# A change to a kernel

A Trainium2 kernel in raw Bass. Each change is traced through the code before it is run; then its result is given, and at the end why.

## The inputs

From the reference program:

~~~python
D_MODEL = 1024
BATCH = 1
SEQ = 256
DEPTH = 2
FOURIER_WIDTH = D_MODEL // 2
FOURIER_GROUPS = 4
CONV_WIDTH = D_MODEL // 2
CONV_KERNEL = 31
HEAD_DIM = 64
N_Q_HEADS = D_MODEL // HEAD_DIM
N_KV_HEADS = N_Q_HEADS // 4
WINDOW = 128
BLOCK = 128
ROPE_THETA = 10000.0
N_EXPERTS = 16
EXPERT_FF = D_MODEL
CAPACITY_FACTOR = 2
EPS = 1e-6
N_EVEN = (DEPTH + 1) // 2
N_ODD = DEPTH // 2
F32 = jnp.float32
DEPTH_2 = 1
GRID_W = 64
CTX_LEN = 256
N_MIX_GROUPS = 4
D_GROUP = D_MODEL // N_MIX_GROUPS
D_MIX = N_MIX_GROUPS * D_GROUP
A_HEADS = 4
A_QK = 32
A_V = D_GROUP // A_HEADS
Q_BLOCK = 128
ROPE_BASE = 10000.0
B_HEADS = 4
B_DIM = D_GROUP // B_HEADS
WIN_R = 8
WIN_C = 16
POOL_SIZES = (2, 4, 8, 16)
POOL_CH = D_GROUP // len(POOL_SIZES)
HY_CH = D_GROUP
HY_ORDER = 2
HY_SHORT = 3
HY_BANDS = 16
HY_EMB = 1 + 2 * HY_BANDS
HY_HIDDEN = 64
HY_SIN_FREQ = 1.0
HY_MIN_DECAY = math.log(1e-2) / 1.5
HY_MAX_DECAY = math.log(1e-2) / 0.3
N_EXPERT_GROUPS = 4
TOPK_GROUPS = 1
TOP_K = 2
def setup_inputs(seed=0):
    out = dict(first_inputs(seed))
    for name, value in second_inputs(seed + 1).items():
        if name != "x":
            out[name + "_2"] = value
    return out
def setup_inputs(seed=0):
    import zlib
    import numpy as np
    out = dict(_drawn_inputs(seed))
    spreads = {}
    factors = {'mix_norm_g': 8.0,
     'ffn_norm_g': 3.786,
     'conv_b': 3.47,
     'conv_ln_g': 8.0,
     'conv_ln_b': 8.0,
     'attn_sink': 8.0,
     'router_b': 8.0,
     'b_rpb_2': 34.04,
     'a_lambda_2': 3.678,
     'pool_scale_2': 2.865}
    for name, (base, spread) in spreads.items():
        noise = np.random.default_rng([zlib.crc32(name.encode()), seed]).standard_normal(out[name].shape)
        drawn = base * np.exp(spread * noise) if base else spread * noise
        out[name] = jnp.asarray(drawn.astype(out[name].dtype))
    for name, factor in factors.items():
        out[name] = (out[name] * factor).astype(out[name].dtype)
    return out
~~~

## The kernel

This version passes the check below. Parts that the changes do not touch are left out, as marked.

~~~python
import math
from contextlib import ExitStack
import numpy as np
import concourse.bass as bass
from concourse import mybir
F32 = mybir.dt.float32
I32 = mybir.dt.int32
U32 = mybir.dt.uint32
ALU = mybir.AluOpType
ACT = mybir.ActivationFunctionType
X = mybir.AxisListType.X
P = 128
D = 1024
KD = D // P
SEQ = 256
NT = SEQ // P
EPS = 1e-6
HALF = D // 2
TAPS = 31
PAD = TAPS // 2
GROUPS = HALF // P
E = 16
# ... lines 23 to 63 left out
BESIDE = (P_MOE_A, P_ADA_2,)
HT_BEFORE = (0, 4, 6, 10, 12, 16, 18)
ROOTS_BEFORE = (0, 1, 2, 4, 5, 7, 9, 11)
GAIN = {1: 3, 2: 4, 3: 5, 4: 6, 6: 7, 5: 8}
GATE_ROW = {0: 1, 2: 2, 4: 3, 5: 4}
ORDER = (*range(14), 15, 16, 14, 17)
COLUMNED = tuple(g for g in ORDER if g % 3 != 2)
def shape_constants():
    p = np.arange(P)
    t = np.arange(SEQ)
    c = {}
    c["ident"] = np.eye(P)
    c["iota"] = np.tile(t, (P, 1))
    c["pidx"] = p[:, None] + P * np.arange(NT)[None]
    sel = np.zeros((P, 2, 3))
    wide = np.zeros((P, 2, 2, P))
    for kk in range(2):
        for n in range(2):
            for cond in range(3):
                sel[32 * (2 * kk + n) + cond, n, cond] = 1
                if cond < 2:
                    wide[32 * (2 * kk + n) + cond, cond, n] = 1
    c["sel"] = sel.reshape(P, -1)
# ... lines 87 to 92 stand in the diff
    c["inv_freq"] = np.tile(10000.0 ** (-np.arange(0, HD, 2) / HD), (P, 1))
    return {k: np.ascontiguousarray(v, np.float32) for k, v in c.items()}
def tiles(a, n=P):
    return a.reshape(-1, n, a.shape[-1]).transpose(1, 0, 2).reshape(n, -1)
def fourier_constants():
    g = np.arange(P)
    t = np.arange(SEQ)
    chan = 2 * np.pi * np.outer(g, g) / P
    time = 2 * np.pi * np.outer(t, t) / SEQ
    s = 1 / math.sqrt(P * SEQ)
    c = {"chan": np.concatenate([np.cos(chan), np.sin(chan)], 1),
         "time_cos": tiles(np.cos(time) * s), "time_sin": tiles(-np.sin(time) * s)}
    return {k: np.ascontiguousarray(v, np.float32) for k, v in c.items()}
def attention_constants():
    q = np.arange(SEQ)
    far = np.abs(q[:, None] - q[None]) > 128
    return {"window": np.ascontiguousarray(tiles(np.where(far, NEG, 0.0)), np.float32)}
def filter_constants():
    t = np.arange(SEQ)
    tn = t / (SEQ - 1)
    ang = 2 * np.pi / SEQ * np.outer(t, np.linspace(1e-4, 15, 16))
    z = np.zeros((P, SEQ))
# ... lines 115 to 122 left out
def mixing_constants():
    q = np.arange(SEQ)
# ... lines 125 to 127 left out
    inv = 10000.0 ** (-np.arange(8) / 8)
# ... lines 129 to 144 left out
def build(nc, A, WHERE):
    with ExitStack() as ctx:
# ... lines 147 to 149 left out
        def S(name):
            if name not in sems:
                sems[name] = ctx.enter_context(nc.semaphore(name))
            return sems[name]
        def then(eng, ins, name):
            made[name] = made.get(name, 0) + 1
            ins.then_inc(S(name), 1)
            eng.wait_ge(S(name), made[name])
# ... lines 158 to 163 left out
        ps = ctx.enter_context(nc.psum_tensor("ps", [P, 8, 512], F32))
# ... lines 165 to 167 left out
        hT = sb("hT", [P, KD, SEQ])
# ... lines 169 to 181 left out
        router_gain = sb("router_gain", [P, KD, E])[:, :, :]
        router_shift = sb("router_shift", [P, KD, E])[:, :, :]
        shift_sum = sb("shift_sum", [P, E])[:, :]
        shift_logit = sb("shift_logit", [P, E])[:, :]
        most_logit = small[:, 8:10]
        W = 18400
        work = sb("work", [P, W])
        class Area:
            def __init__(self, at=0):
                self.at = at
            def __call__(self, *shape, dt=F32):
                n = math.prod(shape)
                v = work[:, self.at:self.at + n]
                self.at += n
                assert self.at <= W, self.at
                if dt is not F32:
                    v = v.bitcast(dt)
                names = [f"d{i}" for i in range(len(shape))]
                if len(shape) == 1:
                    return v
                return v.rearrange(f"p ({' '.join(names)}) -> p {' '.join(names)}",
                                   **{n: s for n, s in zip(names, shape)})
        def C(name):
            return const[:, at("const", name)]
        def col(name, i):
            a = at("cols", name).start + i
            return cols[:, a:a + 1]
# ... lines 209 to 214 stand in the diff
        deal = C("deal").rearrange("p (f m) -> p f m", f=4)
        vector_cols = cols[:, at("cols", "ada_b").start:at("cols", "norm_g").stop]
        eps, tables = small[:, 16:17], iter(range(40, 64))
        ss, inv, rstd, root = small[:, 0:2], small[:, 2:4], small[:, 4:6], small[:, 6:8]
        def beside(n):
            return any(n0 <= n < n0 + 2 for n0 in BESIDE)
        def ring_at(n):
            return n - sum(min(max(n - n0, 0), 2) for n0 in BESIDE)
        def beside_ring(n):
            n0 = max(n0 for n0 in BESIDE if n0 <= n)
            return aside[n0][:, PIECE * (n - n0):PIECE * (n - n0 + 1)]
        def slot(n):
            return beside_ring(n) if beside(n) else ring[:, ring_at(n) % SLOTS, :]
        def arrived(n):
            return S(f"loaded{ring_at(n) % SLOTS}")
        def second_of_pair(n):
            return any(n0 <= n < n0 + 12 * E and (n - n0) % 12 in (1, 3, 5, 7) for n0 in (P_MOE_A, P_MOE_B))
        def loaded(pe, n, rounds=0):
            if beside(n):
                pe.wait_ge(S("x_loaded"), 16 * (1 + sum(n0 <= n for n0 in BESIDE)))
                return
            transfers = sum(not second_of_pair(m) and not beside(m) and (ring_at(n) - ring_at(m)) % SLOTS == 0
# ... lines 237 to 286 left out
        ufT = fourier_area(GROUPS, SEQ)
        ab = fourier_area(NT, GROUPS, 2 * P)
        glu = fourier_area(GROUPS, SEQ + 2 * PAD)
        cv = fourier_area(GROUPS, SEQ)
        sq = fourier_area(GROUPS, SEQ)
        ycat = fourier_area(KD, SEQ)
        lnb = fourier_area(2, SEQ)
# ... lines 294 to 302 left out
        aff = experts_area(NT, E)
# ... lines 304 to 349 left out
        h1T, h2T, fr, fa, ft = [hT[:, n, :] for n in range(5)]
        fnorm = hT[:, 5:7, :].rearrange("p a s -> p (a s)")
# ... lines 352 to 380 left out
        oa_square = hT[:, 0:2, :].rearrange("p a s -> p (a s)").rearrange("p (a d) -> p a d", d=HD)
        oa_root = hT[:, 2, 0:8]
        oa_scale = hT[:, 2, 8:16]
# ... lines 384 to 445 left out
        def score_rows(g):
            return hT[:, 0:REP, :] if g % 3 == 2 else sc[:, g % 3]
        def scores_bank(g):
            return 2 * (g % 2) if g < NKV else 0
        def pe_attention(pe, mm, tr, h_ready, gate_row, ada_piece, ada_block, as_columns):
            h_ready(2)
            for q in range(4):
                loaded(pe, P_QKV + q)
                w = slot(P_QKV + q).rearrange("p (k f) -> p k f", k=2)
                for kk in range(2):
                    k = 2 * q + kk
                    for T in range(NT):
                        for n in range(2):
                            last = mm(ps[:, 2 * T + n, :], hT[:, k, P * T:P * T + P],
                                      w[:, kk, 512 * n:512 * n + 512], k == 0, k == KD - 1)
                last.then_inc(S("piece_used"), 1)
            for q in range(2):
                loaded(pe, P_QKV + 4 + q)
                w = slot(P_QKV + 4 + q).rearrange("p (k f) -> p k f", k=4)
                for kk in range(4):
                    k = 4 * q + kk
                    for T in range(NT):
                        last = mm(ps[:, 4 + T, :], hT[:, k, P * T:P * T + P], w[:, kk, :], k == 0, k == KD - 1)
                last.then_inc(S("piece_used"), 1)
            ada_block(9)
# ... lines 471 to 475 left out
            as_columns(9)
            ada_block(10)
# ... lines 478 to 506 left out
            def beside_probs(g):
                if g == 2:
                    as_columns(12)
                if g in ADA_13_IN_GROUP:
                    if g == 3:
                        pe.wait_ge(S("mod_copied"), copied(12))
                    for kp in ADA_13_IN_GROUP[g]:
                        ada_piece(13, kp)
# ... lines 515 to 521 left out
            as_columns(10)
            scores(0)
            turned_queries(1)
            for g in range(NG + 1):
                if g + 1 < NG:
                    scores(g + 1)
                if g == 0:
                    ada_block(11)
                    pe.wait_ge(S("mod_copied"), copied(9))
                    ada_block(12)
# ... lines 532 to 552 left out
                if g == 6:
                    as_columns(13)
# ... lines 555 to 608 left out
        def dve_attention(dve, v, link, gate_sum, update_x, bias_and_gains, router, columns_out):
# ... lines 610 to 612 left out
            for T in range(NT):
                link(v.tensor_scalar(ang[:, 2, T, :], C("inv_freq"), posf[:, T:T + 1], None, ALU.mult))
# ... lines 615 to 690 left out
        def pe_filters(pe, mm, tr, f):
# ... lines 692 to 703 left out
            elif f == 6:
                pe.wait_ge(S("fsq_ready"), 1)
                for o in range(2):
                    for T in range(NT):
                        for d in range(2):
                            last = mm(ps[:, 6, SEQ * o:SEQ * o + SEQ], ones, fsq[:, T, o, d, :],
# ... lines 710 to 864 left out
        def pe_block2(pe, mm, tr, transposed_norm, h_ready, gate_row, ada_piece, ada_block):
# ... lines 866 to 882 left out
            for T in range(NT):
                for q in range(4):
                    for kk in range(2):
                        k = 2 * q + kk
                        for n in range(2):
                            last = mm(ps[:, 2 * T + n, :], hT[:, k, P * T:P * T + P],
# ... lines 889 to 893 left out
            def feature(f, bank):
                for k in range(KD):
# ... lines 896 to 903 left out
                    last = mm(ps[:, bank, SEQ * (f % 2):SEQ * (f % 2) + SEQ], w, hT[:, k, :], k + f % 2 == 0, k == KD - 1)
                if f % 2:
                    last.then_inc(S("hy_ps"), 1)
            def keys_values(T, bank, rows):
                for k in rows:
                    last = mm(ps[:, bank, :], hT[:, k, P * T:P * T + P], wide_in(4 + k // 2)[:, k % 2, 0:512],
# ... lines 910 to 912 left out
            def pool_in(bank):
                for T in range(NT):
                    for k in range(KD):
                        last = mm(ps[:, bank, SEQ * T:SEQ * T + SEQ], hT[:, k, P * T:P * T + P],
# ... lines 917 to 920 left out
            def four(bank, ins):
                for q, in_ in enumerate(ins):
# ... lines 923 to 1010 left out
            def logits(T, bank):
                pe.wait_ge(S("hT_dve"), HT_BEFORE[5] + T + 1)
                pe.wait_ge(S("hT_act"), HT_BEFORE[5] + T + 1)
                if T == 0:
                    pe.wait_ge(S("router_ready"), 3)
                    mm(ps[:, bank, E:2 * E], ones, shift_sum, True, True)
                for j in range(KD):
                    last = mm(ps[:, bank, 0:E], hT[:, j, P * T:P * T + P], router_gain[:, j, :], T == 1 and j == 0,
                              j == KD - 1)
                last.then_inc(S("logits_ps"), 1)
# ... lines 1021 to 1031 left out
            for g in range(N2 + 1):
# ... lines 1033 to 1090 left out
                if g:
# ... lines 1092 to 1110 left out
                    if g == 9:
                        ada_block(14)
# ... lines 1113 to 1136 left out
            mm(ps[:, 4, E:2 * E], ones, mask[:, 0], False, False)
            mm(ps[:, 4, 2 * E:3 * E], ones, mask[:, 0], False, False)
            x_turned(1, (0, 1))
            logits(1, 7)
            for kp in (0, 1):
                ada_piece(17, kp)
            pe.wait_ge(S("mask_ready"), 4)
            mm(ps[:, 4, E:2 * E], earlier, mask[:, 1], False, True)
            mm(ps[:, 4, 2 * E:3 * E], ones, mask[:, 1], False, True).then_inc(S("rank_ps"), 1)
            for kp in (2, 3):
                ada_piece(17, kp)
# ... lines 1148 to 1166 left out
        def pe_dense(pe, mm, tr, h_ready):
            pe.wait_ge(S("gate_ready"), GATE_ROW[5])
# ... lines 1169 to 1175 left out
            with pe.Fori(0, E // 4) as i:
                for u in range(4):
                    n = P_MOE_C + 6 * u
                    for s in range(2):
                        for q in range(2):
                            loaded(pe, n + 2 * s + q, 3 * i)
                            w = slot(n + 2 * s + q).rearrange("p (k f) -> p k f", k=4)
                            for kk in range(4):
                                k = 4 * q + kk
                                for f in range(4):
                                    c0 = SEQ * (f // 2) + f % 2
                                    last = mm(ps[:, 2 * s + f // 2, SEQ * (f % 2):SEQ * (f % 2) + SEQ],
                                              w[:, kk, c0:SEQ * (f // 2) + SEQ:2], hT[:, k, :],
# ... lines 1189 to 1213 left out
        def pe_routed(pe, mm, tr):
# ... lines 1215 to 1282 left out
            for p in range(E):
# ... lines 1284 to 1300 left out
                if p == 1:
                    pe.wait_ge(S("gate_ready"), GATE_ROW[5])
# ... lines 1303 to 1329 left out
        def act_block2(sc_, act_, norm, hT_out, table_for, ada_rows):
# ... lines 1331 to 1359 left out
            def x_turned(T, bank):
                sc_.wait_ge(S("hT_ps"), 4 * 5 + 2 * T + 2)
                act_(hT[:, 4:8, P * T:P * T + P], ps[:, bank, :].rearrange("p (j s) -> p j s", j=4), ACT.Copy)\
# ... lines 1363 to 1367 left out
            def scaled(T):
                sc_.wait_ge(S("rstd"), ROOTS_BEFORE[6] + 1 + T)
                act_(in_order(xn[:, T, :]), dealt(x[:, T, :]), ACT.Copy, scale=rstd[:, T:T + 1])\
# ... lines 1371 to 1421 left out
            scaled(0)
# ... lines 1423 to 1427 left out
            scaled(1)
# ... lines 1429 to 1452 left out
        def act_routed(sc_, act_):
            for e in range(E):
# ... lines 1455 to 1465 left out
                if e == 1:
                    sc_.wait_ge(S("gate_ready"), GATE_ROW[5])
# ... lines 1468 to 1474 left out
        def dve_block2(dve, v, link, norm_by_tiles, root_of, hT_out, gate_sum, update_x, update_tile, add_tile, router):
            dve.wait_ge(S("last_gain"), 16)
            for T in range(NT):
                root_of(4, T)
                then(dve, v.scalar_tensor_tensor(x[:, T, :], x[:, T, :], rstd[:, T:T + 1], last_gain[:, :],
# ... lines 1480 to 1623 left out
            then(dve, v.tensor_tensor(gate[:, 512:1024], ps[:, 7, :], gate[:, 512:1024], ALU.add), "gate_ready")
            router(2, 5, 1)
            link(v.memset(gsum, NEG))
            link(v.tensor_scalar(base, C("iota")[:, 0:E], float(ROOM), 1.0, ALU.mult, ALU.add))
            def x_turned(T, bank):
                dve.wait_ge(S("hT_ps"), 4 * 5 + 2 * T + 1)
                v.tensor_copy(hT[:, 0:4, P * T:P * T + P], ps[:, bank, :].rearrange("p (j s) -> p j s", j=4))\
                    .then_inc(S("hT_dve"), 1)
            def choose(T, bank):
                t = slice(T, T + 1)
                dve.wait_ge(S("logits_ps"), 5 + T)
                if T == 0:
                    link(v.tensor_copy(shift_logit, ps[:, bank, E:2 * E]))
                link(v.scalar_tensor_tensor(sco[:, T], ps[:, bank, 0:E], rstd[:, t], shift_logit,
# ... lines 1638 to 1653 left out
                link(v.tensor_scalar(gm, C("iota")[:, 0:4], bf[:, 0:1], NEG, ALU.not_equal, ALU.mult))
# ... lines 1655 to 1660 left out
                link(v.tensor_scalar(one, C("iota")[:, 0:E], bf[:, 0:1], None, ALU.is_equal))
                then(dve, v.scalar_tensor_tensor(mask[:, T], C("iota")[:, 0:E], bf[:, 1:2], one,
# ... lines 1663 to 1689 left out
            onehot_part(v, link, 0, 0, 2 * ROOM, C("iota")[:, 1:1 + 2 * ROOM], held)
            link(v.scalar_tensor_tensor(key, counts, float(E), C("iota")[:, 0:E], op0=ALU.mult, op1=ALU.subtract))
# ... lines 1692 to 1695 left out
            link(v.tensor_tensor(perm, C("rank_of").unsqueeze(2).broadcast_to([P, DYN, DYN]),
                                 order.unsqueeze(1).broadcast_to([P, DYN, DYN]), ALU.is_equal))
            link(v.tensor_tensor(grid, perm, C("iota")[:, HELD:E].unsqueeze(1).broadcast_to([P, DYN, DYN]), ALU.mult))
# ... lines 1699 to 1728 left out
            for T in range(NT):
                root_of(7, T)
                then(dve, v.scalar_tensor_tensor(xn[:, T, :], x[:, T, :], rstd[:, T:T + 1], last_gain[:, :],
# ... lines 1732 to 1738 left out
        def onehot_part(v, link, c, lo, hi, numbers, at_):
# ... lines 1740 to 1742 left out
            for T in range(NT):
                ins = v.scalar_tensor_tensor(onehot3[:, c % 2, T, o], numbers, at_[:, T, 1:2],
                                             onehot3[:, c % 2, T, o], op0=ALU.is_equal, op1=ALU.add)
                if T == 0:
                    link(ins)
            made["onehot3_ready"] = made.get("onehot3_ready", 0) + 1
            ins.then_inc(S("onehot3_ready"), 1)
# ... lines 1750 to 1771 left out
        def dve_routed(dve, v):
            def link(ins):
                then(dve, ins, "routed_chain")
# ... lines 1775 to 1785 left out
            def numbered(c):
                n = slots_in(c)
                here_of(c)
                onehot_part(v, link, c, 0, n, C("iota")[:, 0:n], here)
# ... lines 1790 to 1798 left out
            link(v.tensor_tensor(grid, order.unsqueeze(2).broadcast_to([P, DYN, DYN]),
                                 C("rank_of").unsqueeze(1).broadcast_to([P, DYN, DYN]), ALU.is_equal))
            link(v.tensor_tensor(grid, grid, C("slot_at").unsqueeze(1).broadcast_to([P, DYN, DYN]), ALU.mult))
# ... lines 1802 to 1809 left out
            onehot_part(v, link, 0, 2 * ROOM, SEQ, C("iota")[:, 2 * ROOM:SEQ], here)
# ... lines 1811 to 1825 left out
            for e in range(E):
# ... lines 1827 to 1842 left out
                if e == 0:
                    then(dve, v.tensor_tensor(gate.rearrange("p (h f) -> p h f", h=2), ps[:, 0:2, :],
                                              gate.rearrange("p (h f) -> p h f", h=2), ALU.add), "gate_ready")
# ... lines 1846 to 1990 left out
        def _(pe):
            def mm(out, lhsT, rhs, start, stop):
                return pe.matmul(out, lhsT, rhs, start=start, stop=stop, skip_group_check=True)
# ... lines 1994 to 1996 left out
            def as_columns(g):
                pe.wait_ge(S("row_copied"), read(g))
                bank, c0 = columns_at(g)
                for ft in range(4):
                    last = mm(ps[:, bank, c0 + 6 * ft:c0 + 6 * ft + 6], mod_row[:, turned(g) % 2, P * ft:P * ft + P], sel,
                              start=True, stop=True)
                last.then_inc(S("cols_ps"), 1)
            def ada_piece(g, kp):
                n = ada_at(g) + kp
                loaded(pe, n)
                if g < 2:
                    w = slot(n).rearrange("p (k f) -> p k f", k=4)
                    for kk in range(4):
                        q = 32 * (2 * (kk % 2) + kp % 2)
                        last = mm(ps[q:q + 32, ada_bank(g), :], condT[:, 4 * (kp // 2) + kk, :], w[:, kk, :],
                                  kp < 2 and kk < 2, kp >= 2 and kk >= 2)
                    last.then_inc(S("piece_used"), 1)
                    return
                w = slot(n).rearrange("p (k f) -> p k f", k=2)
                for kk in range(2):
                    for h in range(2):
                        q = 32 * (2 * kk + h)
                        last = mm(ps[q:q + 32, ada_bank(g), :], condT[:, 2 * kp + kk, :],
                                  w[:, kk, 512 * h:512 * h + 512], kp == 0, kp == 3)
                last.then_inc(S("piece_used"), 1)
            def ada_block(g):
                if 3 < g < 6:
                    pe.wait_ge(S("row_copied"), g - 1)
                if g == 10:
                    pe.wait_ge(S("row_copied"), 9)
                for kp in range(4):
                    ada_piece(g, kp)
            def adaln():
# ... lines 2030 to 2035 left out
                ada_piece(0, 0)
# ... lines 2037 to 2040 left out
                for kp in range(1, 4):
                    ada_piece(0, kp)
                turned_half(1)
                as_columns(0)
# ... lines 2045 to 2079 left out
            def fourier_conv():
                for kp in range(4):
# ... lines 2082 to 2086 left out
                    for kk in range(2):
                        k = 2 * kp + kk
                        for f in range(8):
                            last = mm(ps[:, f // 2, SEQ * (f % 2):SEQ * (f % 2) + SEQ],
                                      w[:, kk, P * f:P * f + P], hT[:, k, :], k == 0 and f % 2 == 0, k == KD - 1)
                        if k == 2:
                            as_columns(1)
                    last.then_inc(S("piece_used"), 1)
                    if kp == 0:
                        ada_block(1)
                ada_block(2)
                pe.wait_ge(S("mod_copied"), 2)
                for q in range(2):
                    loaded(pe, P_FC_FOURIER + q)
                    w = slot(P_FC_FOURIER + q).rearrange("p (k f) -> p k f", k=4)
                    for kk in range(4):
                        k = 4 * q + kk
                        for f in range(4):
                            last = mm(ps[:, 4 + f // 2, SEQ * (f % 2):SEQ * (f % 2) + SEQ],
                                      w[:, kk, P * f:P * f + P], hT[:, k, :], k == 0 and f % 2 == 0, k == KD - 1)
                    last.then_inc(S("piece_used"), 1)
                pe.wait_ge(S("phase_const"), 16)
                pe.wait_ge(S("ufT_ready"), 2)
                pe.wait_ge(S("sig_ready"), 1)
                pe.wait_ge(S("row_copied"), 3)
                for T in range(NT):
                    for b in range(2):
                        bank = (6, 7, 2, 3)[2 * T + b]
                        for g in range(2):
# ... lines 2116 to 2122 stand in the diff
                    for g in range(2 * b, 2 * b + 2):
                        o = ps[:, 6 + b, SEQ * (g % 2):SEQ * (g % 2) + SEQ]
                        for T in range(NT):
                            mm(o, ab[:, T, g, 0:P], fcos[:, T, :], T == 0 and g % 2 == 0, False)
                            last = mm(o, ab[:, T, g, P:2 * P], fsin[:, T, :], False, T == NT - 1)
                    last.then_inc(S("yf_ps"), 1)
                for g in range(4, 6):
                    ada_block(g)
                    if g == 4:
                        as_columns(3)
                def out_rows(kp, kk):
                    n = P_FC_OUT[kp]
                    loaded(pe, n)
                    k = 2 * kp + kk
                    for T in range(NT):
                        for h in range(2):
                            last = mm(ps[:, 2 * T + h, :], ycat[:, k, P * T:P * T + P],
                                      slot(n)[:, D * kk + 512 * h:D * kk + 512 * h + 512], k == 0, False)
                    if kk:
                        last.then_inc(S("piece_used"), 1)
                pe.wait_ge(S("row_copied"), 6)
                pe.wait_ge(S("yf_ready"), 2)
# ... lines 2145 to 2151 stand in the diff
                out_rows(1, 0)
                pe.wait_ge(S("sq_ready"), 1)
                for g in range(GROUPS):
                    last = mm(ps[:, 5, SEQ:2 * SEQ], ones, sq[:, g, :], False, g == GROUPS - 1)
                last.then_inc(S("ln_ps"), 1)
                out_rows(1, 1)
                gate_row(0, 0)
                pe.wait_ge(S("aside_arg"), 1)
                ada_block(6)
                pe.wait_ge(S("yc_ready"), 4)
                for T in range(NT):
                    for kp in (2, 3):
                        loaded(pe, P_FC_OUT[kp])
                        for kk in range(2):
                            for h in range(2):
                                last = mm(ps[:, 2 * T + h, :], ycat[:, 2 * kp + kk, P * T:P * T + P],
                                          slot(P_FC_OUT[kp])[:, D * kk + 512 * h:D * kk + 512 * h + 512],
                                          False, kp == 3 and kk == 1)
                        if T:
                            last.then_inc(S("piece_used"), 1)
                    if T == 0:
                        last.then_inc(S("out_ps"), 1)
# ... lines 2174 to 2176 left out
                    pe.wait_ge(S("x_loaded"), 80)
                    pe.wait_ge(S("xe_dve"), 28 + (12, 20)[T])
                w = side[:, 0 if first else 1, :].rearrange("p (k f) -> p k f", k=4)
                for kk in range(4):
                    k = kk if first else 4 + kk
                    last = mm(ps[:, 6, :], hcT[:, k, P * T:P * T + P], w[:, kk, :], k == 0, k == KD - 1)
                if not first:
                    last.then_inc(S("ctx_ps"), 1)
            def experts(n0, layer, k, site, late):
                if layer:
                    pe.wait_ge(S("gate_ready"), 2)
                    ada_block(late)
                else:
                    pe.wait_ge(S("row_copied"), read(late))
                for T in range(NT):
                    pe.wait_ge(S("x_ready"), 2 * k - 1 + T)
                    for h in range(2):
                        for j in range(4):
                            last = tr(ps[:, 4 + h if T == 0 else h, P * j:P * j + P],
                                      dealt(x[:, T, :])[:, h, j])
                        last.then_inc(S("hT_ps"), 1)
                pe.wait_ge(S("router_ready"), layer + 1)
# ... lines 2199 to 2218 stand in the diff
                last.then_inc(S("chosen_ps"), 1)
                pe.wait_ge(S("mask_ready"), layer + 1)
                mm(ps[:, 5, 0:E], earlier, chosen[:, 0], True, True)
                mm(ps[:, 5, E:2 * E], ones, chosen[:, 0], False, False)
                mm(ps[:, 5, E:2 * E], earlier, chosen[:, 1], False, True).then_inc(S("rank_ps"), 1)
                as_columns(late + 1)
                def gather(c, h, bank):
                    for j in range(4):
                        o = slice(P * (4 * h + j), P * (4 * h + j) + P)
                        for T in range(NT):
                            last = mm(ps[:, bank, P * j:P * j + P], xn[:, T, o],
                                      onehot[:, T, 4 * c:4 * c + 4].rearrange("p e c -> p (e c)"),
                                      j + T == 0, T == NT - 1)
                    return last
                def scatter(e):
                    pe.wait_ge(S("ye_ready"), layer * E + e + 1)
                    for T in range(NT):
                        for j in range(4):
                            last = mm(ps[:, j, SEQ * T:SEQ * T + SEQ], spread[32 * j:32 * j + 32, P * T:P * T + P],
                                      ye[32 * j:32 * j + 32, :], e == 0 and T == 0, False)
                    last.then_inc(S("scattered"), 1)
                pe.wait_ge(S("xn_act"), k + 1)
# ... lines 2241 to 2244 left out
                for e in range(E):
# ... lines 2246 to 2267 left out
                    if e == 1:
                        pe.wait_ge(S("mod_copied"), copied(late + 1))
# ... lines 2270 to 2316 left out
            for kp in range(3):
                ada_piece(8, kp)
            transposed_norm(2, 2, 0)
            ada_piece(8, 3)
            pe_attention(pe, mm, tr, h_ready, gate_row, ada_piece, ada_block, as_columns)
            experts(P_MOE_B, 1, 3, 3, 15)
            pe_block2(pe, mm, tr, transposed_norm, h_ready, gate_row, ada_piece, ada_block)
        @block.scalar
        def _(sc_):
# ... lines 2326 to 2340 left out
            def adaln():
# ... lines 2342 to 2348 left out
                for n in range(2):
# ... lines 2350 to 2352 left out
                    for j in (4 * n + 2, 4 * n + 3):
                        act_(hT[:, j, :], ps[:, 5 + 2 * n, SEQ * (j % 2):SEQ * (j % 2) + SEQ], ACT.Identity,
                             scale=gain[:, 0, j:j + 1], bias=mod[:, 0, j % 4, n, 0:1]).then_inc(S("hT_act"), 1)
            def norm(k, late=None):
# ... lines 2357 to 2363 left out
                if late:
# ... lines 2365 to 2367 left out
                if late:
                    x_turned(k, 1)
                    table_for(ACT.Exp)
                    if k == 3:
                        ada_rows(late)
                else:
                    scaled(k)
            def norm_by_tiles(k, scale):
# ... lines 2376 to 2381 left out
                if scale:
                    scaled(k)
            def scaled(k):
                sc_.wait_ge(S("rstd"), ROOTS_BEFORE[k] + 1)
                if k in (1, 3):
                    act_(in_order(xn[:, 0, :]), dealt(x[:, 0, :]), ACT.Copy, scale=rstd[:, 0:1])\
                        .then_inc(S("xn_act"), 1)
                else:
                    act_(xn[:, 0, :], x[:, 0, :], ACT.Copy, scale=rstd[:, 0:1]).then_inc(S("xn_act"), 1)
            def x_turned(k, T):
                sc_.wait_ge(S("hT_ps"), 4 * k + 2 * T + 2)
                act_(hT[:, 4:8, P * T:P * T + P], ps[:, 5 - 4 * T, :].rearrange("p (j s) -> p j s", j=4), ACT.Copy)\
                    .then_inc(S("hT_act"), 1)
            def hT_out(k, use, site, cond, bank0=4):
                sc_.wait_ge(S("gain_ready"), GAIN[use])
                for b in (2, 3):
                    sc_.wait_ge(S("hT_ps"), 4 * k + b + 1)
                    for j in (2 * b, 2 * b + 1):
                        q = SEQ * (j % 2)
                        act_(hT[:, j, :], ps[:, bank0 + b, q:q + SEQ], ACT.Identity, scale=gain[:, use, j:j + 1],
                             bias=mod[:, 3 * site, j % 4, j // 4, cond:cond + 1]).then_inc(S("hT_act"), 1)
            def fourier_conv():
                sc_.wait_ge(S("piece_used"), P_ADA_1)
                act_(sq.rearrange("p (a g) s -> p a (g s)", a=2), ps[:, 2:4, :], ACT.Sigmoid)\
                    .then_inc(S("sig_ready"), 1)
                ada_rows(2)
                for b in range(2):
                    sc_.wait_ge(S("piece_used"), P_FC_FOURIER + 2)
                    act_(ufT[:, 2 * b:2 * b + 2, :], ps[:, 4 + b, :].rearrange("p (g s) -> p g s", g=2), ACT.Copy)\
                        .then_inc(S("ufT_ready"), 1)
                for b in range(4):
                    sc_.wait_ge(S("ab_ps"), b + 1)
                    act_(ab[:, b // 2, 2 * (b % 2):2 * (b % 2) + 2, :],
                         ps[:, (6, 7, 2, 3)[b], :].rearrange("p (g s) -> p g s", g=2), ACT.Copy)\
                        .then_inc(S("ab_ready"), 1)
                ada_rows(3)
                for b in range(2):
                    sc_.wait_ge(S("yf_ps"), b + 1)
                    act_(ycat[:, 2 * b:2 * b + 2, :], ps[:, 6 + b, :].rearrange("p (g s) -> p g s", g=2), ACT.Copy)\
                        .then_inc(S("yf_ready"), 1)
# ... lines 2422 to 2433 stand in the diff
                ada_rows(6)
            def experts(n0, layer, k, site, late):
                norm(k, late)
                sc_.wait_ge(S("lg_ready"), layer + 1)
                act_(aff, aff, ACT.Exp).then_inc(S("exp_ready"), 1)
                scaled(k)
                ada_rows(late + 1)
                sc_.wait_ge(S("gather_ps"), 2 * layer + 2)
                for j in range(4, KD):
                    act_(xe[:, 0, j, :], ps[:, 7, P * (j - 4):P * (j - 4) + P], ACT.Identity,
                         scale=gain[:, site, j:j + 1], bias=mod[:, 3 * site, j % 4, j // 4, 0:1])\
                        .then_inc(S("xe_act"), 1)
                for e in range(E):
                    sc_.wait_ge(S("piece_used"), n0 + 12 * e + 8)
                    if e:
                        sc_.wait_ge(S("hid_ready"), layer * E + e)
                    act_(act, ps[:, 4, 0:SEQ], ACT.Silu).then_inc(S("act_ready"), 1)
                    sc_.wait_ge(S("hidT_ps"), layer * E + e + 1)
                    act_(hidT, ps[:, 7, SEQ:2 * SEQ].rearrange("p (a b) -> p a b", a=2), ACT.Copy)\
                        .then_inc(S("hidT_ready"), 1)
                    if layer and e in (4, 8):
                        sc_.wait_ge(S("ctx_ps"), e // 4)
# ... lines 2456 to 2476 left out
        def _(dve):
            v = nc.vector
            def link(ins):
                then(dve, ins, "dve_chain")
# ... lines 2481 to 2485 left out
            def adaln():
# ... lines 2487 to 2501 left out
                for n in range(2):
# ... lines 2503 to 2511 left out
                    for j in (4 * n, 4 * n + 1):
                        v.tensor_scalar(hT[:, j, :], ps[:, 4 + 2 * n, SEQ * (j % 2):SEQ * (j % 2) + SEQ],
# ... lines 2514 to 2531 left out
            def root_of(k, T):
# ... lines 2533 to 2536 left out
                inverse(link, v, rstd[:, t], root[:, t], inv[:, t], ss[:, t], lambda ins: then(dve, ins, "rstd"))
            def norm_by_tiles(k):
                for T in range(NT):
                    root_of(k, T)
                v.tensor_scalar(xn[:, 1, :], x[:, 1, :], rstd[:, 1:2], None, ALU.mult).then_inc(S("xn_dve"), 1)
            def norm(k, turned=False):
# ... lines 2543 to 2549 left out
                inverse(link, v, rstd, root, inv, ss, lambda ins: then(dve, ins, "rstd"))
                if k in (1, 3):
                    v.tensor_scalar(in_order(xn[:, 1, :]), dealt(x[:, 1, :]), rstd[:, 1:2], None, ALU.mult)\
                        .then_inc(S("xn_dve"), 1)
                else:
                    v.tensor_scalar(xn[:, 1, :], x[:, 1, :], rstd[:, 1:2], None, ALU.mult).then_inc(S("xn_dve"), 1)
            def x_turned(k, T):
                dve.wait_ge(S("hT_ps"), 4 * k + 2 * T + 1)
                v.tensor_copy(hT[:, 0:4, P * T:P * T + P], ps[:, 4 - 4 * T, :].rearrange("p (j s) -> p j s", j=4))\
                    .then_inc(S("hT_dve"), 1)
            def hT_out(k, use, site, cond, bank0=4):
                for b in (0, 1):
                    dve.wait_ge(S("hT_ps"), 4 * k + b + 1)
                    for j in (2 * b, 2 * b + 1):
                        q = SEQ * (j % 2)
                        v.tensor_scalar(hT[:, j, :], ps[:, bank0 + b, q:q + SEQ], gain[:, use, j:j + 1],
                                        mod[:, 3 * site, j % 4, j // 4, cond:cond + 1], ALU.mult, ALU.add)\
                            .then_inc(S("hT_dve"), 1)
            def gate_sum(site, bank0=6):
                dve.wait_ge(S("gate_bias"), 16 * (site + 1))
                dve.wait_ge(S("gate_ps"), GATE_ROW[site])
                then(dve, v.tensor_tensor(gate[:, :].rearrange("p (n f) -> p n f", n=2), ps[:, bank0:bank0 + 2, :],
                                          gate[:, :].rearrange("p (n f) -> p n f", n=2), ALU.add), "gate_ready")
            def gate_half(layer, site, half):
                dve.wait_ge(S("side_ps"), 8 * layer + half + 1)
                dve.wait_ge(S("gate_bias"), 16 * (site + 1))
                for j in (2 * half, 2 * half + 1):
                    r = slice(32 * j, 32 * j + 32)
                    ins = v.tensor_tensor(gate[r, 0:SEQ], ps[r, 6, SEQ * (j % 2):SEQ * (j % 2) + SEQ],
                                          gate[r, SEQ * j:SEQ * j + SEQ], ALU.add)
                then(dve, ins, "gate_added")
            def add_tile(T, bank):
                n = bank.shape[1]
                x_ = x[:, T, :].rearrange("p (n f) -> p n f", n=n)
                then(dve, v.tensor_tensor(x_, bank, x_, ALU.add), "x_ready")
            def update_tile(T, bank, chain="dve_chain"):
                n = bank.shape[1]
                then(dve, v.tensor_tensor(tmp[:, T, :].rearrange("p (n f) -> p n f", n=n), bank,
                                          gate[:, :].rearrange("p (n f) -> p n f", n=n), ALU.mult), chain)
                then(dve, v.tensor_tensor(x[:, T, :], x[:, T, :], tmp[:, T, :], ALU.add), "x_ready")
            def update_x(banks, second=None):
                for T in range(NT):
                    if T and second:
                        dve.wait_ge(S("piece_used"), second)
                    update_tile(T, banks(T))
            def fourier_conv():
                link(v.memset(glu, 0.0))
                dve.wait_ge(S("sig_ready"), 1)
                for b in range(2):
# ... lines 2599 to 2605 stand in the diff
                        w = col("conv_w", g * TAPS + tap)
                        src = glu[:, g, tap:tap + SEQ]
                        if tap == 0:
                            ins = v.tensor_scalar(cv[:, g, :], src, w, col("conv_b", g), ALU.mult, ALU.add)
                        else:
                            dve.wait_ge(S("dve_chain"), start + GROUPS * (tap - 1) + g + 1)
                            ins = v.scalar_tensor_tensor(cv[:, g, :], src, w, cv[:, g, :], op0=ALU.mult, op1=ALU.add)
# ... lines 2613 to 2629 stand in the diff
                router(0, 1)
                gate_sum(0)
                dve.wait_ge(S("out_ps"), 1)
                update_x(lambda T: ps[:, 2 * T:2 * T + 2, :], P_ADA_7)
            def router(layer, site, cond=0):
                dve.wait_ge(S("routers"), 32)
                shift = mod[:, 3 * site, :, :, cond].rearrange("p f n -> p n f")
                link(v.tensor_tensor(router_gain, routers[:, layer], gain[:, site, :].unsqueeze(2)
                                     .broadcast_to([P, KD, E]), ALU.mult))
                link(v.tensor_tensor(router_shift.rearrange("p (n f) e -> p n f e", n=2),
                                     routers[:, layer].rearrange("p (n f) e -> p n f e", n=2),
                                     shift.unsqueeze(3).broadcast_to([P, 2, 4, E]), ALU.mult))
                then(dve, v.reduce_sum(shift_sum, router_shift.rearrange("p k e -> p e k"), X), "router_ready")
            def experts(n0, layer, k, site, late):
# ... lines 2644 to 2654 stand in the diff
                v.tensor_tensor(aff, aff, mx.unsqueeze(2).broadcast_to([P, NT, E]), ALU.subtract)\
                    .then_inc(S("lg_ready"), 1)
                dve.wait_ge(S("exp_ready"), layer + 1)
                link(v.reduce_sum(mx, aff, X))
                link(v.reciprocal(mx, mx))
                v.tensor_tensor(aff, aff, mx.unsqueeze(2).broadcast_to([P, NT, E]), ALU.mult)\
                    .then_inc(S("aff_ready"), 1)
                dve.wait_ge(S("affT_ps"), layer + 1)
                for r in range(CAP // 8):
                    src = affT[0:E, :] if r else ps[0:E, 5, 0:SEQ]
                    link(v.max(vals[0:E, :], src))
                    then(dve, v.match_replace(affT[0:E, :], vals[0:E, :], src, -1.0),
                         "chosen_ready" if r == CAP // 8 - 1 else "dve_chain")
                dve.wait_ge(S("chosen_ps"), layer + 1)
                then(dve, v.tensor_scalar(chosen, ps[:, 4, 64:64 + NT * E].rearrange("p (t e) -> p t e", t=NT), 0.0,
                                          None, ALU.is_lt), "mask_ready")
                link(v.tensor_tensor(share, aff, chosen, ALU.mult))
                dve.wait_ge(S("rank_ps"), layer + 1)
                link(v.scalar_tensor_tensor(spot, ps[:, 5, 0:NT * E].rearrange("p (t e) -> p t e", t=NT), 1.0, chosen,
                                            op0=ALU.add, op1=ALU.mult))
                def find(c):
                    for T in range(NT):
                        ins = v.tensor_tensor(onehot[:, T, 4 * c:4 * c + 4],
                                              C("iota")[:, 1:CAP + 1].unsqueeze(1).broadcast_to([P, 4, CAP]),
                                              spot[:, T, 4 * c:4 * c + 4].unsqueeze(2).broadcast_to([P, 4, CAP]),
                                              ALU.is_equal)
                    then(dve, ins, "onehot_ready")
# ... lines 2682 to 2700 left out
                for e in range(E):
# ... lines 2702 to 2711 left out
                    if e == 0:
                        columns_out(late)
                        columns_out(late + 1)
                        dve.wait_ge(S("mod_copied"), copied(late + 1))
                        bias_and_gains(late, late + 2, [(5, (5, 1)) if layer else (2, (2, 0))])
# ... lines 2717 to 2740 left out
def layout(I):
# ... lines 2742 to 2744 left out
    cols = {
# ... lines 2746 to 2749 left out
        "conv_w": np.asarray(I["conv_w"])[0].reshape(TAPS, GROUPS, P).transpose(2, 1, 0).reshape(P, -1),
# ... lines 2751 to 2806 left out
~~~

## The check

Each version is built for the chip and then run in the instruction-level simulator with its race detector on. The run must end, and the outputs must be finite and agree with the reference within bounds. A version can fail by a data race, a semaphore race, a deadlock, NaN or inf, wrong values, a read of memory that it has not written, or a refusal by the build. The simulator fills memory that was never written with NaN and refuses most reads of bytes that still belong to an earlier tile. The race detector takes semaphore waits and drains, with what follows from them, as order. Queue order serves between TensorE's matmuls and transposes, except in the row-tile case below; on another engine it does not order a compute instruction's write after an earlier compute instruction's read, whatever the distance. It also counts as data races, when nothing orders them, two engines on one PSUM bank and 32-partition quadrant, reads included; two matmuls from different row tiles of one tiling mode into one bank and quadrant; and two Pool instructions in which different Q7 cores both read or both write the same 16 partitions, the cores being counted from each operand's start partition. A wait on an engine's compute instruction covers its earlier compute instructions. Most reads of SBUF or PSUM bytes last written under another tensor's name are refused, padding included.

## Change 1, to the kernel above

~~~diff
--- before.py
+++ after.py
@@ -87,6 +87,7 @@
     c["wide"] = wide.reshape(P, -1)
     c["ones"] = np.ones((P, P))
     c["deal"] = (p[:, None, None] == 4 * (p % 32)[None, None] + np.arange(4)[None, :, None]).reshape(P, -1) * 1.0
+    c["fold"] = (p[:, None] % 32 == np.arange(E)[None]) * 1.0
     c["earlier"] = (p[:, None] < p[None]) * 1.0
     c["rank_of"] = np.tile(RANK_OF, (P, 1))
     c["slot_at"] = np.tile(SLOT_AT[HELD:], (P, 1)) + 1
@@ -209,6 +210,7 @@
         ident = C("ident")
         ones = C("ones")
         earlier = C("earlier")
+        fold = C("fold")
         sel = C("sel")
         wide = C("wide").rearrange("p (c n m) -> p c n m", c=2, n=2)
         pidx = C("pidx")
@@ -2116,7 +2118,7 @@
                             last = mm(ps[:, bank, SEQ * g:SEQ * g + SEQ], ufT[:, 2 * b + g, P * T:P * T + P],
                                       fchan, True, True)
                         last.then_inc(S("ab_ps"), 1)
-                pe.wait_ge(S("glu_ready"), 1)
+                pe.wait_ge(S("conv_steps"), 1)
                 ada_block(3)
                 for b in range(2):
                     pe.wait_ge(S("ab_ready"), 4)
@@ -2145,7 +2147,7 @@
                 out_rows(0, 0)
                 as_columns(4)
                 out_rows(0, 1)
-                pe.wait_ge(S("conv_ready"), 1)
+                pe.wait_ge(S("conv_steps"), 2)
                 for g in range(GROUPS):
                     last = mm(ps[:, 5, 0:SEQ], ones, cv[:, g, :], g == 0, g == GROUPS - 1)
                 last.then_inc(S("ln_ps"), 1)
@@ -2199,20 +2201,30 @@
                 for T in range(NT):
                     pe.wait_ge(S("hT_dve"), HT_BEFORE[k] + T + 1)
                     pe.wait_ge(S("hT_act"), HT_BEFORE[k] + T + 1)
-                    if T == 0:
-                        mm(ps[:, 5, 0:E], ones, shift_sum, True, True).then_inc(S("logits_ps"), 1)
                     for j in range(KD):
-                        last = mm(ps[:, 4, E * T:E * T + E], hT[:, j, P * T:P * T + P], router_gain[:, j, :],
-                                  T + j == 0, j == KD - 1)
+                        q = 32 * (j % 4)
+                        last = mm(ps[q:q + E, 4, P * T:P * T + P], router_gain[:, j, :], hT[:, j, P * T:P * T + P],
+                                  T == 0 and j < 4, j >= 4)
+                last.then_inc(S("logit_parts"), 1)
+                mm(ps[:, 5, 0:E], ones, shift_sum, True, True).then_inc(S("logits_ps"), 1)
+                if layer == 0:
+                    as_columns(late)
+                pe.wait_ge(S("parts_ready"), layer + 1)
+                for T in range(NT):
+                    last = mm(ps[:, 0, E * T:E * T + E], act[:, P * T:P * T + P], fold, T == 0, True)
                 last.then_inc(S("logits_ps"), 1)
-                as_columns(late)
+                if layer:
+                    as_columns(late)
+                else:
+                    pe.wait_ge(S("gate_ready"), 1)
+                for kp in range(2):
+                    ada_piece(late + 1, kp)
                 pe.wait_ge(S("aff_ready"), layer + 1)
                 for T in range(NT):
                     last = tr(ps[0:E, 5, P * T:P * T + P], aff[:, T, :])
                 last.then_inc(S("affT_ps"), 1)
-                if layer == 0:
-                    pe.wait_ge(S("gate_ready"), 1)
-                ada_block(late + 1)
+                for kp in range(2, 4):
+                    ada_piece(late + 1, kp)
                 pe.wait_ge(S("chosen_ready"), layer + 1)
                 for T in range(NT):
                     last = tr(ps[:, 4, 64 + E * T:64 + E * T + E], affT[0:E, P * T:P * T + P], E)
@@ -2422,12 +2434,12 @@
                 for g in range(4, 6):
                     ada_rows(g)
                 table_for(ACT.Sqrt)
-                sc_.wait_ge(S("centred"), 1)
+                sc_.wait_ge(S("conv_steps"), 3)
                 act_(sq, cv, ACT.Square).then_inc(S("sq_ready"), 1)
                 sc_.wait_ge(S("aside_arg"), 1)
                 act_(sq[:, 0, :], lnb[:, 0, :], ACT.Sqrt).then_inc(S("aside_done"), 1)
                 table_for(ACT.Silu)
-                sc_.wait_ge(S("scaled"), 1)
+                sc_.wait_ge(S("conv_steps"), 4)
                 for g in range(GROUPS):
                     act_(ycat[:, 4 + g, :], cv[:, g, :], ACT.Silu, scale=col("ln_g", g), bias=col("ln_b", g))\
                         .then_inc(S("yc_ready"), 1)
@@ -2599,7 +2611,7 @@
                     ins = v.tensor_tensor(glu[:, 2 * b:2 * b + 2, PAD:PAD + SEQ],
                                           ps[:, b, :].rearrange("p (g s) -> p g s", g=2),
                                           sq[:, 2 * b:2 * b + 2, :], ALU.mult)
-                then(dve, ins, "glu_ready")
+                then(dve, ins, "conv_steps")
                 start = made["dve_chain"]
                 for tap in range(TAPS):
                     for g in range(GROUPS):
@@ -2613,17 +2625,17 @@
                         made["dve_chain"] += 1
                         ins.then_inc(S("dve_chain"), 1)
                 dve.wait_ge(S("dve_chain"), made["dve_chain"])
-                v.tensor_copy(lnb[:, 0, 0:1], cv[:, 0, 0:1]).then_inc(S("conv_ready"), 1)
+                then(dve, v.tensor_copy(lnb[:, 0, 0:1], cv[:, 0, 0:1]), "conv_steps")
                 dve.wait_ge(S("ln_ps"), 1)
                 link(v.tensor_scalar(lnb[:, 1, :], ps[:, 5, 0:SEQ], 1.0 / HALF, None, ALU.mult))
                 then(dve, v.tensor_tensor(cv, cv, lnb[:, 1:2, :].broadcast_to([P, GROUPS, SEQ]), ALU.subtract),
-                     "centred")
+                     "conv_steps")
                 dve.wait_ge(S("ln_ps"), 2)
                 then(dve, v.tensor_scalar(lnb[:, 0, :], ps[:, 5, SEQ:2 * SEQ], 1.0 / HALF, EPS, ALU.mult, ALU.add),
                      "aside_arg")
                 dve.wait_ge(S("aside_done"), 1)
                 inverse(link, v, lnb[:, 1, :], sq[:, 0, :], lnb[:, 0, :], sq[:, 1, :])
-                then(dve, v.tensor_tensor(cv, cv, lnb[:, 1:2, :].broadcast_to([P, GROUPS, SEQ]), ALU.mult), "scaled")
+                then(dve, v.tensor_tensor(cv, cv, lnb[:, 1:2, :].broadcast_to([P, GROUPS, SEQ]), ALU.mult), "conv_steps")
                 dve.wait_ge(S("cols_ps"), 4)
                 link(v.tensor_copy(mod[:, 3:5].rearrange("p b f n c -> p (b f n c)"), ps[:, 4, 24:72]))
                 bias_and_gains(3, 5, [(1, (1, 0))])
@@ -2644,11 +2656,13 @@
                 rb = rows[:, at("rows", f"router_b{layer}")]
                 mx = small[:, 8:10]
                 norm(k, turned=True)
+                dve.wait_ge(S("logit_parts"), layer + 1)
+                v.tensor_copy(act, ps[:, 4, 0:SEQ]).then_inc(S("parts_ready"), 1)
                 dve.wait_ge(S("logits_ps"), 2 * layer + 1)
                 link(v.tensor_tensor(shift_logit, ps[:, 5, 0:E], rb, ALU.add))
                 dve.wait_ge(S("logits_ps"), 2 * layer + 2)
                 for T in range(NT):
-                    ins = v.scalar_tensor_tensor(aff[:, T], ps[:, 4, E * T:E * T + E], rstd[:, T:T + 1], shift_logit,
+                    ins = v.scalar_tensor_tensor(aff[:, T], ps[:, 0, E * T:E * T + E], rstd[:, T:T + 1], shift_logit,
                                                  op0=ALU.mult, op1=ALU.add)
                 link(ins)
                 link(v.reduce_max(mx, aff, X))
~~~

### Trace

1. Hunks in order.
   - `c["fold"]`: a new [128, 16] constant between `deal` and `earlier`, 64 bytes a partition; a view `fold = C("fold")` goes with it.
   - PE, ACT and DVE in `fourier_conv`: `glu_ready`, `conv_ready`, `centred` and `scaled` become counts 1 to 4 of `conv_steps`.
   - PE `experts`: logits are formed transposed in four quadrants of bank 4, columns 0:256, then folded from `act` into bank 0, columns 0:32. `logit_parts` and `parts_ready` are new. The shift matmul to bank 5 moves after both T. `as_columns(late)` and two `ada_piece(late + 1, ...)` move.
   - DVE `experts`: `act` is copied from bank 4, and the logits are read from bank 0.

2. Does every `conv_steps` wait meet the right event? The DVE increments in program order: after the glu products, after the copy into `lnb[:, 0, 0:1]`, after the mean subtraction and after the scaling. `then` makes the DVE wait for each count before going on. PE waits 1, then 2; ACT waits 3, then 4. The old meanings map one to one, and 2 cannot arrive before 1 completes. Is there a cycle? The third step needs `ln_ps` 1, which PE gives after waiting for 2; the fourth needs `aside_done`, which ACT gives after `sq_ready`, itself after 3. The chain runs forward. Whether left-out lines use an old name is not visible; every printed use is converted.

3. The quadrant matmuls. `q = 32 * (j % 4)`, `lhsT` is `router_gain[:, j, :]` [128, 16], `rhs` is [128, 128], and the output is `ps[q:q + 16, 4, P*T:P*T+128]`: 16 by 128, legal, starting at partitions 0, 32, 64 or 96. The operands span all 128 rows, so only column tiles differ and no two row tiles meet in a bank.

4. Flags by hand. T=0, j=0: start clears bank 4 in quadrant 0 only; j=1, 2, 3 do the same for quadrants 1, 2, 3. j=4 to 7 come without start and add to columns 0:128. T=1, j=0: no start; columns 128:256 of quadrant 0 were cleared by T=0 and nothing has set them since, so the matmul overwrites. j=4 adds. The Trainium skill's PSUM page says that `first_mm` clears the whole bank over the written quadrants and that a clear bit means overwrite, so the sums are j + (j+4) in each quadrant for both tiles. The last one carries `logit_parts`; matmuls complete in program order, which covers the earlier fifteen.

5. Is bank 4 free when these begin? The T=0 transposes filled banks 4 and 5; the DVE reads 4 and ACT reads 5. The T=0 waits on `hT_dve` and `hT_act`, each `HT_BEFORE[k] + 1`, cover both reads. The shift matmul into bank 5 now follows the T=1 waits as well, so it is no earlier than before.

6. `v.tensor_copy(act, ps[:, 4, 0:SEQ])` reads all 128 partitions, though 16 to 31 of each quadrant were not named by the new matmuls. Could they be NaN? `tr(ps[:, 4 + h ...])` at T=0, h=0 wrote all 128 partitions and 512 columns with values of x. Clearing bits leaves data alone, so those rows are finite old values. In `fold`, `p % 32 == e` with e below 16 gives them weight zero: finite times zero adds nothing.

7. The fold. `lhsT = act[:, P*T:P*T+P]` [128, 128], `rhs = fold` [128, 16], output [128 tokens, 16]. For token t and expert e the sum is over p = e, 32+e, 64+e, 96+e: all eight j. T=0 starts bank 0; T=1 writes columns 16:32, whose bits are clear, so it overwrites. The DVE reads `ps[:, 0, E*T:E*T+E]` with `rstd[:, T:T+1]`, tokens on partitions as before. Values agree up to rounding.

8. Bank 0 before the fold. T=1 transposes went to banks 0 and 1; the DVE's read of bank 0 is covered by the `hT_dve` wait for T=1. Could `ada_rows(15)` on ACT still be reading a bank the fold writes, since in layer 1 the `row_copied` wait now follows the fold? `ada_block(late)` runs before the transposes into 4, 5, 0 and 1, so its result cannot lie in bank 0 without being overwritten before it is copied. That closes by the transposes' own destinations.

9. `act` as a DVE destination. Its size is 256 columns, as `act_(act, ps[:, 4, 0:SEQ], ACT.Silu)` shows. Earlier PE readers of shared work space: layer 0 has the `out_ps` wait just before the DVE's `update_x` and the `piece_used` wait in it, after PE's reads of `ycat`. In layer 1 the previous Silu data precedes layer 0's residual update. PE reads `act` after `parts_ready`. The next writer, Silu, waits `piece_used` at `n0 + 12 * e + 8`, which PE raises after the fold. The offset of `act` is left out.

10. Semaphore counts. `logits_ps`: layer 0 gives 1 (shift) and 2 (fold); layer 1 gives 3 and 4; block 2 waits 5+T. The DVE waits `2*layer+1` and `2*layer+2`. `logit_parts` and `parts_ready` reach 1 and 2, with waits `layer + 1`. Cycle: PE needs `parts_ready`, the DVE needs `logit_parts`, raised earlier in PE's order. No loop.

11. Moved columns. Could layer 0's `as_columns(late)` hit bank 4 while the DVE copies it? Before the change it was already unordered with DVE reads of bank 4 and, through `shift_logit`, bank 5; a passing version therefore excludes both for that block. In layer 1 it now runs beside the DVE's read of bank 0. `columns_at` is left out, so bank 0 is not excluded by a printed line; nothing printed shows it either.

12. Moved ada pieces. Two come before `aff_ready`, unordered with the DVE read of bank 0. `ada_bank` is left out. Group 7 keeps `pe.wait_ge(S("gate_ready"), 1)` in front, which covers the `gate_sum(0)` read of banks 6 and 7; in layer 1 the pieces follow `as_columns(late)` and its `row_copied` wait. Piece order stays kp 0, 1, 2, 3 with nothing else consuming the ring between, so `loaded` and `piece_used` are unchanged. `gate_ready` 1 comes from the DVE ahead of its `experts`, so no cycle appears.

13. `fold` as data: `C("fold")` needs an entry in the constant layout; every entry of `shape_constants` reaches SBUF by code that is left out. Growth is 64 bytes.

14. Weighing. No printed line gives a certain fault. The riskiest access is the copy of bank 4 with half of each quadrant unwritten by the new matmuls; the full-height transposes `tr(ps[:, 4 + h if T == 0 else h, ...])` and the zero rows of `fold` close it. Next is bank 0, read by the DVE beside the moved columns and pieces, where the banks are unseen. The forecast is a pass, with a bank conflict as the remaining risk.

Verdict before the run: it passes the check (chance of passing: 80 in 100).

### Result

The version passed the check. It also gave the right result on a Trainium2 chip.

## Why change 1 passed

A near version failed with a data race:

~~~text
PsumBankConflict: PSUM bank conflict (core 0): PE WRITE(ps) and the earlier DVE READ(ps) both use PSUM bank 5, partitions 0-31, and nothing orders them: the earlier instruction is DVE instruction #181 and engine PE is only synchronized with DVE instructions through #180.
Prior Instruction I-9734 : DVE TensorTensor wait:S[logits_ps]>=1 out=[dt.float32@shift_logit_set:[[16, 128], [1, 16]]] in=[dt.float32@ps_set+2560:[[4096, 128], [1, 16]], dt.float32@rows_set:[[256, 128], [1, 16]]] op=AluOpType.add  update:S[dve_chain]++1
[cut]
~~~

From that version to this one:

~~~diff
--- before.py
+++ after.py
@@ -2212,5 +2212,5 @@
                 pe.wait_ge(S("parts_ready"), layer + 1)
                 for T in range(NT):
-                    last = mm(ps[:, 5, E + E * T:2 * E + E * T], act[:, P * T:P * T + P], fold, False, True)
+                    last = mm(ps[:, 0, E * T:E * T + E], act[:, P * T:P * T + P], fold, T == 0, True)
                 last.then_inc(S("logits_ps"), 1)
                 if layer:
@@ -2663,5 +2663,5 @@
                 dve.wait_ge(S("logits_ps"), 2 * layer + 2)
                 for T in range(NT):
-                    ins = v.scalar_tensor_tensor(aff[:, T], ps[:, 5, E + E * T:2 * E + E * T], rstd[:, T:T + 1], shift_logit,
+                    ins = v.scalar_tensor_tensor(aff[:, T], ps[:, 0, E * T:E * T + E], rstd[:, T:T + 1], shift_logit,
                                                  op0=ALU.mult, op1=ALU.add)
                 link(ins)
~~~

The tightest place is the fold's destination. After the shift matmul into `ps[:, 5, 0:E]`, the only DVE event that PE waits for before the fold is `parts_ready`, which the DVE raises on the copy `v.tensor_copy(act, ps[:, 4, 0:SEQ])`; in layer 0 `as_columns(late)` also waits `row_copied`, before `parts_ready`. The DVE's next printed instruction reads bank 5: `link(v.tensor_tensor(shift_logit, ps[:, 5, 0:E], rb, ALU.add))`. No wait in front of the fold covers that read.

The near version folded into `ps[:, 5, E + E * T:2 * E + E * T]`. Its message names the read, DVE #181, waiting `logits_ps`, and says PE is synchronized only through #180, likely the copy. The PE write's instruction is cut; the differing lines make it likely the fold. The columns are disjoint (0:16 against 16:48), but the rule, from the check, the message and the Trainium skill's PSUM page, goes by bank and 32-partition quadrant.

Here the fold goes to `ps[:, 0, E * T:E * T + E]`. The DVE's earlier read of bank 0, the T=1 transposes, is covered by `pe.wait_ge(S("hT_dve"), HT_BEFORE[k] + T + 1)`. `T == 0` as the start flag supplies the clear that the near version left to the shift matmul. PE's next printed use of bank 5, the transposes of `aff`, waits `aff_ready`, which comes after the shift read.

The trace in hindsight. Steps 7 and 8 decide it: the fold's start flag and bank 0 being free before it. The trace never asked what `parts_ready` leaves uncovered, the shift read of bank 5, so the reason for choosing bank 0 is missing; step 5 treats bank 5 only up to the shift matmul. Step 14 ranks the copy of bank 4 first, a value risk that steps 4 and 6 close.

Steps 9, 11, 12 and 13 rest on left-out lines: the offset of `act`, `columns_at`, `ada_bank` and the constant layout. Step 11 also leans on the passing version. The result settles these for the simulator: no conflict of the moved columns and pieces with the DVE's read of bank 0, and `fold` is loaded. The chip run shows only a right result.

To carry over. When a matmul is put behind a wait on one instruction of another engine, check whether that engine's next instruction reads the same PSUM bank and quadrant: the wait does not cover it, and disjoint columns do not help.
